# A change to a kernel

A Trainium2 kernel in raw Bass. Each change is traced through the code before it is run; then its result is given, and at the end why.

## The inputs

From the reference program:

~~~python
D_MODEL = 1024
BATCH = 1
SEQ = 512
DEPTH = 2
GRID_W = 64
CTX_LEN = 256
HEAD_DIM = 64
D_MIX = D_MODEL
A_HEADS = D_MIX // (2 * HEAD_DIM)
A_DIM = A_HEADS * HEAD_DIM
B_Q_HEADS = D_MIX // (2 * HEAD_DIM)
B_KV_HEADS = max(1, B_Q_HEADS // 4)
B_Q_DIM = B_Q_HEADS * HEAD_DIM
B_KV_DIM = B_KV_HEADS * HEAD_DIM
C_HEADS = D_MIX // HEAD_DIM
C_DIM = C_HEADS * HEAD_DIM
EVEN_SPLITS = (3 * A_DIM, A_DIM, A_HEADS, A_HEADS, A_HEADS, A_HEADS, B_Q_DIM, B_KV_DIM, B_KV_DIM)
IN_EVEN = sum(EVEN_SPLITS)
IN_ODD = 3 * C_DIM
SHORT_CONV = 3
DELTA_CHUNK = 64
Q_BLOCK = 128
NA_ROWS_MAX = 8
NA_COLS = 16
ROPE_THETA = 10000.0
N_EXPERTS = 16
EXPERT_FF = D_MODEL
EC_CAPACITY = 2
N_EVEN = (DEPTH + 1) // 2
N_ODD = DEPTH // 2
EPS = 1e-6
F32 = jnp.float32
kernel_name = 'hybrid_deltanet_gqa_natten_ecmoe_dit'
~~~

The reference program's inputs, by name, type and shape:

~~~text
x: float32 [1, 512, 1024]
c: float32 [1, 1024]
ctx: float32 [1, 256, 1024]
c_ctx: float32 [1024]
ada_w: float32 [2, 1024, 6144]
ada_b: float32 [2, 6144]
ln1_g: float32 [2, 1024]
ln2_g: float32 [2, 1024]
even_w_in: float32 [1, 1024, 2848]
even_conv_w: float32 [1, 3, 1536]
even_a_log: float32 [1, 2, 8]
even_dt_bias: float32 [1, 2, 8]
even_out_norm_g: float32 [1, 64]
even_q_norm_g: float32 [1, 64]
even_k_norm_g: float32 [1, 64]
even_w_out: float32 [1, 1024, 1024]
odd_w_in: float32 [1, 1024, 3072]
odd_rpb: float32 [1, 16, 15, 31]
odd_w_out: float32 [1, 1024, 1024]
router_w: float32 [2, 1024, 16]
expert_w_gate: float32 [2, 16, 1024, 1024]
expert_w_up: float32 [2, 16, 1024, 1024]
expert_w_down: float32 [2, 16, 1024, 1024]
final_norm_g: float32 [1024]
~~~

## The kernel

This version passes the check below. Parts that the changes do not touch are left out, as marked.

~~~python
from contextlib import ExitStack
import numpy as np
import concourse.bass as bass
from concourse import mybir
from concourse.alu_op_type import AluOpType as ALU
ACT = mybir.ActivationFunctionType
AX = mybir.AxisListType.X
F32 = mybir.dt.float32
P = 128
D = 1024
KT = D // P
CTX, LAT = 256, 512
TOK = CTX + LAT
CT, LT = CTX // P, LAT // P
NT = CT + LT
# ... lines 16 to 18 left out
NE = 16
CAP_L, CAP_C = 2 * LAT // NE, 2 * CTX // NE
EPS = 1e-6
# ... lines 22 to 24 left out
LO = CTX + PADL
# ... lines 26 to 112 left out
def build(nc, t, out):
    ctx = ExitStack()
    with ctx:
# ... lines 116 to 119 left out
        ps = ctx.enter_context(nc.psum_tensor("ps", [P, 8, 512], F32))
        hs = sb("h", NT * D)
        H = hs[:, :].rearrange("p (t d) -> p t d", t=NT)
# ... lines 123 to 129 left out
        MOD = modT_t[:, :].rearrange("p (l v i k) -> p l v i k", l=2, v=2, i=6)
# ... lines 131 to 135 left out
        SCALE = scale_t[:, :].rearrange("p (l w v k) -> p l w v k", l=2, w=2, v=2)
        stat_t = sb("stats", 32)
        eps_t = sb("eps", 2)
        EPSC, ONE = eps_t[:, 0:1], eps_t[:, 1:2]
# ... lines 140 to 148 left out
        hl_rows = nc.dram_tensor("hl_rows", [LAT, D], F32, kind="Internal").ap()
        hc_rows = nc.dram_tensor("hc_rows", [CTX, D], F32, kind="Internal").ap()
# ... lines 151 to 159 left out
        def landed(pe, u):
            pe.wait_ge(w_land[u % RING], 16 * (u // RING + 1 + (3 * NPAIR if u >= U_MOE[0] else 0)))
# ... lines 162 to 207 left out
        def gate_at(l, w, v):
            return GATE[:, w, v, :] if l == 0 else GATE[:, 0, w, :]
# ... lines 210 to 236 left out
        def ada_finish_dve(dve, l, rows):
            done = 2 * l + rows[0]
            dve.wait_ge(modT_mm, done + 1)
            for r in rows:
                for m in range(4):
                    for a in range(2):
                        src = ps[:, finish_bank(l, r), m * P:(m + 1) * P].rearrange("p (g b v) -> p g b v", g=2, b=2)
                        src = src[:, a, :, 0:2].rearrange("p b v -> p v b")
# ... lines 245 to 256 left out
        sq_ok = sem("sq_ok")
        rt_ok = sem("rt_ok")
        rc_ok = sem("rc_ok")
# ... lines 260 to 275 left out
        def norm_act(act, n, tiles, junk, ctx_too, w, A, ready, by_tile=False):
# ... lines 277 to 279 left out
            for i, tt in enumerate(tiles):
                ready(act, i)
                if i >= 2:
                    act.wait_ge(sq_ok, tiles0 + i - 1)
                nc.scalar.activation(junk[:, i % 2, :], H[:, tt, :], ACT.Square, accum_out=stat_t[:, tt:tt + 1]) \
                    .then_inc(sq_ok, 1)
                if by_tile:
                    act.wait_ge(sq_ok, tiles0 + i + 1)
                    nc.scalar.activation(stat_t[:, 8 + tt:9 + tt], stat_t[:, tt:tt + 1], ACT.Sqrt, bias=EPSC, scale=1.0 / D) \
                        .then_inc(rt_ok, 1)
            if not by_tile:
                act.wait_ge(sq_ok, tiles0 + len(tiles))
                act.wait_ge(dve_first, 1)
                nc.scalar.activation(stat_t[:, 8 + lo:8 + NT], stat_t[:, lo:NT], ACT.Sqrt,
                                     bias=EPSC, scale=1.0 / D).then_inc(rt_ok, 1)
# ... lines 295 to 297 left out
            for k in range(KT):
                act.wait_ge(tr_ok, KT * runs + k + 1)
                nc.scalar.activation(A[:, k, 0:CTX], ps[:, 2 * (k % 2) + 1, 0:CTX], ACT.Identity,
                                     scale=SCALE[:, int(n[-1]), w, 1, k:k + 1], bias=MOD[:, int(n[-1]), 1, 3 * w, k:k + 1]) \
                    .then_inc(ac_ok, 1)
        def norm_rows_dve(dve, n, tiles, xn):
            dve.wait_ge(rt_ok, roots_before(n) + 1)
            nc.vector.reciprocal(stat_t[:, 16 + tiles[0]:16 + NT], stat_t[:, 8 + tiles[0]:8 + NT]).then_inc(rc_ok, 1)
            dve.wait_ge(rc_ok, roots_before(n) + 1)
# ... lines 307 to 309 left out
        def norm_row_dve(dve, n, i, tt, xn):
            dve.wait_ge(rt_ok, roots_before(n) + i + 1)
            nc.vector.reciprocal(stat_t[:, 16 + tt:17 + tt], stat_t[:, 8 + tt:9 + tt]).then_inc(rc_ok, 1)
            dve.wait_ge(rc_ok, roots_before(n) + i + 1)
            nc.vector.tensor_scalar(xn[:, tt, :], H[:, tt, :], stat_t[:, 16 + tt:17 + tt], None, ALU.mult).then_inc(xn_ok, 1)
        def norm_dve(dve, n, w, A, by_column=False):
            runs, tiles0, ctx0 = before(n)
            dve.wait_ge(modT_ok, MODULATED[n])
            for k in range(KT):
                dve.wait_ge(tr_ok, KT * runs + k + 1)
                dst, src = A[:, k, LO:LO + LAT], ps[:, 2 * (k % 2), :]
                if by_column:
                    dst = dst.rearrange("p (c r) -> p r c", r=8)
                    src = src.rearrange("p (r c) -> p r c", r=8)
# ... lines 324 to 339 left out
        A = region(0, KT * AW, "p (k t) -> p k t", k=KT)
# ... lines 341 to 350 left out
        EG, EK, EGL, GLAST = small(3), small(4), small(5), small(6)
        SS, RS = small(7, 192), region(16096, 104)
        RSUM = RS[:, 0:48]
        NEGM = RS[:, 48:52]
        RINV = RS[:, 56:104]
# ... lines 356 to 414 left out
        def first_turned_act(act):
# ... lines 416 to 420 left out
            for k in range(KT):
                nc.scalar.activation(A[:, k, 0:CTX], A[:, k, 0:CTX], ACT.Identity,
                                     scale=SCALE[:, 0, 0, 1, k:k + 1], bias=MOD[:, 0, 1, 0, k:k + 1]).then_inc(ac_ok, 1)
# ... lines 424 to 463 left out
        def proj_act(act):
            gates_logs_act(act)
            for tt in range(NT):
# ... lines 467 to 471 left out
                nc.scalar.activation(SQJ[:, tt % 2, :], QKB[:, tt, :], ACT.Square).then_inc(head_sq, 1)
            act.wait_ge(head_ss, NT)
            nc.scalar.activation(SS[:, 64:124], SS[:, 0:60], ACT.Sqrt, bias=EPSC, scale=1.0 / HD).then_inc(head_rt, 1)
# ... lines 475 to 488 left out
        def gates_logs_dve(dve, step):
# ... lines 490 to 500 left out
            nc.vector.reciprocal(GB[:, :, :, 1, :], v4(TMPG)).then_inc(ab_beta, 1)
# ... lines 502 to 509 left out
        def gates_logs_act(act):
# ... lines 511 to 514 left out
            nc.scalar.activation(TMPE, TMPG, ACT.Exp, scale=-1.0).then_inc(ab_e, 1)
            nc.scalar.activation(ALOG, ALOG, ACT.Exp).then_inc(ab_e, 1)
            nc.scalar.activation(GB[:, :, :, 1, :], AB[:, :, :, 1, :], ACT.Exp, scale=-1.0).then_inc(ab_e, 1)
            act.wait_ge(ab_e, 4)
            nc.scalar.activation(TMPE, TMPE, ACT.Ln, bias=ONE).then_inc(ab_e, 1)
# ... lines 520 to 524 left out
        def gates_sums_pe(pe):
            pe.wait_ge(ab_la, 1)
            pe.wait_ge(masks_in, 16)
# ... lines 528 to 541 left out
        masks_in = sem("masks_in")
# ... lines 543 to 606 left out
        SCORES = ps[:, 0:3, :].rearrange("p b n -> p (b n)")
# ... lines 608 to 688 left out
        def gqa_dve(dve, step):
            def maxima(n):
# ... lines 691 to 693 left out
                for e in range(2):
                    i = 2 * (n % 2) + e
                    src = ps[:, 2 * e, 0:CTX] if short(n) else SCORES[:, TOK * e:TOK * e + TOK]
                    nc.vector.tensor_reduce(NEGM[:, i:i + 1], src, AX, ALU.max, negate=True).then_inc(gq_max, 1)
# ... lines 698 to 707 left out
            def inverse(tt):
                dve.wait_ge(gq_exp, exps(4 * tt + 4))
                sums = RSUM[:, 8 * tt:8 * tt + 8]
                if tt >= CT:
                    late = sums.rearrange("p (c e) -> p c e", e=2)[:, :, 0]
                    step(nc.vector.tensor_tensor(late, late, RINV[:, 8 * tt:8 * tt + 8].rearrange("p (c e) -> p c e", e=2)[:, :, 0],
                                                 ALU.add))
                nc.vector.reciprocal(RINV[:, 8 * tt:8 * tt + 8], sums).then_inc(gq_rinv, 1)
# ... lines 716 to 735 left out
        def gqa_act(act):
            def exponentials(n):
# ... lines 738 to 740 left out
                if short(n):
                    for e in range(2):
                        act.wait_ge(gq_max, at + e + 1)
                        nc.scalar.activation(PB[:, n % 2, e, 0:CTX], ps[:, 2 * e, 0:CTX], ACT.Exp, bias=NEGM[:, i + e:i + e + 1],
                                             accum_out=RSUM[:, at + e:at + e + 1]).then_inc(gq_exp, 1)
                    return
                act.wait_ge(gq_max, at + 1)
                nc.scalar.activation(PB[:, n % 2, 0, 0:512], ps[:, 0, :], ACT.Exp, bias=NEGM[:, i:i + 1],
                                     accum_out=RSUM[:, at:at + 1]).then_inc(gq_exp, 1)
                act.wait_ge(gq_max, at + 2)
                nc.scalar.activation(PB[:, n % 2, 1, :], SCORES[:, TOK:2 * TOK], ACT.Exp, bias=NEGM[:, i + 1:i + 2],
                                     accum_out=RSUM[:, at + 1:at + 2]).then_inc(gq_exp, 1)
                nc.scalar.activation(PB[:, n % 2, 0, 512:TOK], ps[:, 1, 0:256], ACT.Exp, bias=NEGM[:, i:i + 1],
                                     accum_out=RINV[:, at:at + 1]).then_inc(gq_exp, 1)
# ... lines 755 to 760 left out
            def inverses(tt):
# ... lines 762 to 907 left out
        ATB = region(5120, 2048, "p (b h n) -> p b h n", b=2, h=8)
# ... lines 909 to 970 left out
        def dnorm_act(act):
            act.wait_ge(cv_outd, AK // P)
            act.wait_ge(cv_outa, AK // P)
            for tt in range(NT):
                if tt >= 2:
                    act.wait_ge(head_ss, NT + tt - 1)
                nc.scalar.activation(DJ(tt), QKVT[:, tt, 0:AK].rearrange("p (w n) -> p w n", w=2), ACT.Square).then_inc(head_sq, 1)
        def dnorm_roots_act(act):
            act.wait_ge(head_ss, 2 * NT)
            nc.scalar.activation(DSS[:, 1, :], DSS[:, 0, :], ACT.Sqrt, bias=EPSC).then_inc(head_rt, 1)
# ... lines 981 to 1176 left out
        def decay_exp_act(act, n):
            act.wait_ge(dn_e, first_decay(n) + n + 1)
            nc.scalar.activation(DECAY(n), DECAY(n), ACT.Exp, scale=-1.0).then_inc(dn_e, 1)
# ... lines 1180 to 1189 left out
        def levels_act(act, g):
# ... lines 1191 to 1193 left out
            for t_ in range(2):
# ... lines 1195 to 1197 left out
                nc.scalar.activation(GT[32:64, t_, :], ps[32:64, LBANK[t_][0], :], ACT.Copy, scale=-1.0).then_inc(dn_la, 1)
# ... lines 1199 to 1206 left out
            for t_ in range(2):
# ... lines 1208 to 1214 left out
                nc.scalar.copy(w[32:64, 1, t_, :, 0:32], pair_psum(slice(32, 64), LBANK[t_][0], 1)).then_inc(dn_la, 1)
# ... lines 1216 to 1231 left out
        def chunk_act(act, i):
# ... lines 1233 to 1243 left out
            for h in range(8):
                last = nc.scalar.activation(DO[:, h, :], ps[:, 2 + i % 2, h * HD:(h + 1) * HD], ACT.Copy,
                                            scale=v4(EG)[:, tt, d, h:h + 1])
# ... lines 1247 to 1465 left out
        def dn_pool(pool):
            pool.wait_ge(masks_in, 32)
# ... lines 1468 to 1504 left out
        def decays_first(sp):
            sp.wait_ge(gq_pv, PAIRS)
            sp.wait_ge(gq_o, NT)
            sp.dma_start(AMASK, t["masks"].rearrange("p (d n) -> p d n", d=2)).then_inc(masks_in, 16)
# ... lines 1509 to 1522 left out
        def dn_sync(sp):
# ... lines 1524 to 1538 left out
            def back(i):
                if i >= 2:
                    sp.wait_ge(dn_cp, cp("av", i - 2))
                to = ATB[:, i % 2].rearrange("p h n -> p (h n)").rearrange("p (t n) -> p t n", t=2)
                if i < FIRST:
                    to = H[:, 2 + 2 * (i % 2):4 + 2 * (i % 2), 0:512]
# ... lines 1545 to 1581 left out
        def gated_square(act, n):
# ... lines 1583 to 1585 left out
            nc.scalar.activation(OJ[:, n % 2, :], YC[:, YORDER[n], 0:512], ACT.Square).then_inc(head_sq, 1)
# ... lines 1587 to 1661 left out
        def outproj_pe(pe, u0, tiles, ycols, mm_sem, ok_sem, base=0):
# ... lines 1663 to 1679 left out
        def outproj_dve(dve, l, u0, mm_sem, prod_sem, ok_sem, PROD, banks=(4, 5, 6, 7)):
            tiles, base = routed_tiles(l), OP0 * l
            n, last = 2 * len(tiles), len(tiles) - 1
            for j in range(n):
# ... lines 1684 to 1686 left out
                else:
                    dve.wait_ge(w_free, u0 + KT)
# ... lines 1689 to 1694 left out
                hh = H[:, tt, half * 512:half * 512 + 512]
                nc.vector.tensor_tensor(hh, hh, PROD[:, j % 4, :], ALU.add).then_inc(prod_sem, 1)
# ... lines 1697 to 1725 left out
        def route_turn_pe(pe, l, n, halves=(0, 1)):
# ... lines 1727 to 1733 left out
            for half in halves:
                for k in range(4):
                    tr = pe.transpose(ps[:, TURN_BANKS[l][half], k * P:(k + 1) * P], H[:, tt, cols(4 * half + k)], IDENT)
# ... lines 1737 to 1795 left out
        def route_act(act, l):
            root_table(act)
            for n, tt in enumerate(routed_tiles(l)):
                act.wait_ge(op_x, OP0 * l + 2 * n + 2)
                if n >= 2:
                    act.wait_ge(sq_ok, tiles_before(l) + n - 1)
                nc.scalar.activation(MJ[:, n % 2, :], H[:, tt, :], ACT.Square, accum_out=stat_t[:, tt:tt + 1]).then_inc(sq_ok, 1)
# ... lines 1803 to 1807 left out
                act.wait_ge(sq_ok, tiles_before(l) + n + 1)
                nc.scalar.activation(stat_t[:, 8 + tt:9 + tt], stat_t[:, tt:tt + 1], ACT.Sqrt, bias=EPSC, scale=1.0 / D) \
                    .then_inc(rt_ok, 1)
# ... lines 1811 to 1828 left out
        def route_root_dve(dve, l, n):
            tt = routed_tiles(l)[n]
            dve.wait_ge(rt_ok, tile_roots_before(l) + n + 1)
            nc.vector.reciprocal(stat_t[:, 16 + tt:17 + tt], stat_t[:, 8 + tt:9 + tt]).then_inc(rc_ok, 1)
        def route_rows_dve(dve, l, n):
            tt = routed_tiles(l)[n]
            dve.wait_ge(rc_ok, tile_roots_before(l) + n + 1)
            nc.vector.tensor_scalar(XM[:, tt, :], H[:, tt, :], stat_t[:, 16 + tt:17 + tt], None, ALU.mult).then_inc(xn_ok, 1)
# ... lines 1837 to 1841 left out
        def route_logits_dve(dve, l, n):
# ... lines 1843 to 1847 left out
            nc.vector.scalar_tensor_tensor(AFF[:, tt, :], LG[:, tt, :], stat_t[:, 16 + tt:17 + tt],
                                           CVEC[:, 1 if tt < CT else 0, :], ALU.mult, ALU.add).then_inc(rl_ok, 1)
        XM = region(0, NT * D, "p (t d) -> p t d", t=NT)
        MJ = region(13312, 2 * D, "p (b d) -> p b d", b=2)
        XP = region(6144, 1024, "p (k s) -> p k s", k=KT)
        XSC = region(7168, 512, "p (k s) -> p k s", k=KT)
        HID, HIDC = region(7680, D), region(8704, 512)
        HT = region(9728, 1024, "p (k s) -> p k s", k=KT)
        HTC = region(10752, 512, "p (k s) -> p k s", k=4)
        SIL, SILC = region(11264, D), region(12288, 512)
# ... lines 1858 to 1861 left out
        XG, XGC = region(13312, D), region(14336, D)
        YL = [region(18432, D), region(14336, D)]
        YC0 = region(15360, 512)
        GATEC = region(30144, 512)
        MORE = region(19456, 8 * D, "p (s j n) -> p s j n", s=4, j=2)
        LATE = [region(first, 2 * D, "p (j n) -> p j n", j=2) for first in (15360, 17408)] + [
            H[:, 0:2, :], region(0, 2 * D, "p (j n) -> p j n", j=2), GATE[:, 1]]
        apart = region(27648, D)
        LATE.append(bass.AP(apart.tensor, apart.offset, [apart.ap[0], [31137 - 27648, 2], [1, D]]))
# ... lines 1871 to 1873 left out
        PICKF = region(29768, 2 * CAP_L)
        PICKU = region(29896, CAP_L).bitcast(mybir.dt.uint32)
        TOKL, TOKC = (region(29960 + 8 * i, 8).bitcast(mybir.dt.uint32) for i in range(2))
        WSL, WSC = region(29976, 8), region(29984, 8)
# ... lines 1878 to 1886 left out
        h_mm, h_add = sem("h_mm"), sem("h_add")
# ... lines 1888 to 1890 left out
        BACK0 = 2 * NT
# ... lines 1892 to 1894 left out
        pair_sems = ("x_free x_mm xs sil hid ht_mm ht yl xsc htc yc got gotc stored addl addc back gatec").split()
        mp = {n: sem("mp_" + n) for n in pair_sems}
        NPAIR = NE // 2
# ... lines 1898 to 1910 left out
        def pick_act(act, l):
# ... lines 1912 to 1916 left out
            else:
                act.wait_ge(xn_ok, tiles_before(1) + LT)
                act.dma_start(xm_rows[(NT - 1) * P:NT * P, :], XM[:, NT - 1, :]).then_inc(mp["stored"], 16)
            act.wait_ge(mo["sidt"], l + 1)
            if l == 0:
                for e in range(2):
                    r = slice(2 * CAP_C * e, 2 * CAP_C * e + 2 * CAP_C)
                    nc.scalar.copy(WSC[r, :], ps[r, 5, C0 + e:C0 + NE:2])
            for e in range(2):
                r = slice(CAP_L * e, CAP_L * e + CAP_L)
                last = nc.scalar.copy(WSL[r, :], ps[r, 5, e:NE:2])
            last.then_inc(mo["ste"], 1)
        def pick_dve(dve, l, step):
# ... lines 1930 to 1937 left out
            step(nc.vector.reciprocal(MX[:, 2, t0:NT], MX[:, 1, t0:NT]))
# ... lines 1939 to 1963 left out
            if l == 0:
# ... lines 1965 to 1969 left out
                for n in range(2):
                    to = PICKF[C0:C0 + NE, (2 + n) * CAP_C:(3 + n) * CAP_C]
                    nc.vector.tensor_scalar(to, picks, 2.0, float(n), ALU.mult, ALU.add)
            nc.vector.tensor_copy(TOPS[0:NE, 0:CAP_L], TOPS[0:NE, CAP_L:2 * CAP_L]).then_inc(mo["sid"], 1)
            dve.wait_ge(mo["sidt"], l + 1)
            for e in range(2):
                r = slice(CAP_L * e, CAP_L * e + CAP_L)
                last = nc.vector.tensor_copy(TOKL[r, :], ps[r, 4, e:NE:2])
            last.then_inc(mo["sg"], 1)
            if l == 0:
                for e in range(2):
                    r = slice(CAP_C * e, CAP_C * e + CAP_C)
                    last = nc.vector.tensor_copy(TOKC[r, :], ps[r, 4, C0 + e:C0 + NE:2])
                last.then_inc(mo["sg"], 1)
            for e in range(2):
                r = slice(CAP_L * e, CAP_L * e + CAP_L)
# ... lines 1986 to 2000 left out
        TAKE = region(13312, 1024, "p (b j n) -> p b j n", b=2, j=LT)
        def slots_of_tokens(p):
            ids = IDS[p // 4][:, p % 4 * P:(p % 4 + 1) * P]
            for j in range(LT):
                last = nc.vector.tensor_scalar(TAKE[:, p % 2, j, :], ids, float(-CTX - P * j), PIDX, ALU.add, ALU.is_equal)
            last.then_inc(mp["xsc"], 1)
        def rows_sync(sp, l):
# ... lines 2008 to 2011 left out
            for n, i in enumerate(tiles):
                sp.wait_ge(op_x, OP0 * l + 2 * n + 2)
                if l == 0:
                    to = hc_rows[i * P:(i + 1) * P, :] if i < CT else hl_rows[(i - CT) * P:(i - CT + 1) * P, :]
                    sp.dma_start(to, H[:, i, :]).then_inc(mp["stored"], 16)
# ... lines 2017 to 2024 left out
            if l == 1:
                sp.wait_ge(mp["stored"], 16 * (2 * NT + LT))
                first_rows(sp, l, (11,))
        def turned(l, p):
            return 2 * p + 1 if l == 0 else 2 * NPAIR + p + 1
        def siluds(l, p):
            return 2 * p + 2 if l == 0 else 2 * NPAIR + p + 1
        def hidden(l, p, part):
            return 3 * p + part + 1 if l == 0 else 3 * NPAIR + 2 * p + part + 1
# ... lines 2034 to 2040 left out
        def landings(l, p, i, u0):
            n = 24 * p + i
            s = n % SLOTS[l]
            first = u0 // RING + 3 * NPAIR * l if s < 8 else 3 if s < 12 else 6
            return first + n // SLOTS[l] + 1
        def used(l, p, m):
            return 24 * (NPAIR * l + p) + 8 * m + 8
        BACK_BANKS = (0, 1, 6, 7)
        TOKEN_BANK = (6, 0)
        def moe_pe(pe, l, u0):
            def product(p, m, lat_src, ctx_src, bank, bank_c):
                for k in range(KT):
                    us = []
                    if m == 0 and k % 4 == 0:
                        pe.wait_ge(mp["xs"], 2 * (NPAIR * l + p) + (k // 4 + 1 if l == 0 else 2))
                    if m == 2 and k == 0:
                        pe.wait_ge(mp["ht"], 2 * NPAIR * l + 2 * p + 2)
# ... lines 2058 to 2064 stand in the diff
                        for g in range(0, P, wide):
                            e = g // 64
                            mm = pe.matmul(ps[g:g + wide, bank + n, :], lat_src[:, k, g:g + wide],
                                           us[e][:, n * 512:(n + 1) * 512], start=(k == 0), stop=(k == KT - 1))
                            if l == 1 and n == 1 and k % 2 == 1:
                                mm.then_inc(mp["x_free"], 1)
                    if l == 0:
                        if m == 0 and k == 0:
# ... lines 2073 to 2075 left out
                        for e in range(2):
                            for n in range(2):
# ... lines 2078 to 2080 left out
                                if n == 1 and k % 2 == 1:
                                    mm.then_inc(mp["x_free"], 1)
# ... lines 2083 to 2087 left out
            def turn_tokens(p):
                if l == 1 and p > 0:
                    pe.wait_ge(mp["xsc"], NPAIR + p)
                    for k in range(KT):
                        for j in range(LT):
                            mm = pe.matmul(ps[:, k // 4, k % 4 * P:(k % 4 + 1) * P], XM[:, CT + j, cols(k)], TAKE[:, p % 2, j, :],
                                           start=(j == 0), stop=(j == LT - 1))
                    mm.then_inc(mp["x_mm"], 1)
                    return
                pe.wait_ge(mp["got"], 16 * (NPAIR * l + p + 1))
# ... lines 2098 to 2105 left out
            def back_to_tokens(p, groups):
                for g in groups:
                    if 8 * p + g >= 4:
                        pe.wait_ge(h_add, BACK0 + 8 * p + g - 3)
                    j, half = g // 2, g % 2
                    pe.matmul(ps[:, 4 + g % 4, :], ONEHOT[:, j * P:(j + 1) * P], YL[l][:, half * 512:half * 512 + 512],
                              start=True, stop=True).then_inc(h_mm, 1)
            def last_back():
                for g in range(BACK0):
                    if g >= 4:
                        pe.wait_ge(h_add, g - 3)
                    j, half = g // 2, g % 2
                    if j < LT:
                        hot, y = ONEHOT0[:, j * P:(j + 1) * P], YL[0][:, half * 512:half * 512 + 512]
                    else:
                        c = 2 * P * (j - LT) + half
                        hot, y = ONEHOTC[:, c:c + 2 * P - 1:2], YC0
                    pe.matmul(ps[:, BACK_BANKS[g % 4], :], hot, y, start=True, stop=True).then_inc(h_mm, 1)
            def pair(p):
# ... lines 2125 to 2130 left out
                if p > 0:
                    pe.wait_ge(mp["yl"], NPAIR * l + p)
                    if l == 0:
                        pe.wait_ge(mp["yc"], p)
                    else:
                        back_to_tokens(p - 1, range(4))
                product(p, 1, XP, rows_c, 2, 5)
                if l == 1 and p > 0:
                    back_to_tokens(p - 1, range(4, 8))
                if p + 1 < NPAIR:
# ... lines 2141 to 2153 left out
            pe.wait_ge(mo["ste"], l + 1)
            pe.wait_ge(mo["sg_all"], l + 1)
            pe.wait_ge(gate_ok, 6)
            turn_tokens(0)
            for p in range(NPAIR):
                pair(p)
            pe.wait_ge(mp["yl"], NPAIR * (l + 1))
            if l == 0:
# ... lines 2162 to 2168 stand in the diff
                    act.wait_ge(mp["x_mm"], turned(l, p) + 1)
                    for k in range(KT):
                        last = nc.scalar.activation(XSC[:, k, :], ps[:, 4, k * 64:(k + 1) * 64], ACT.Identity,
                                                    scale=SCALE[:, 0, 1, 1, k:k + 1], bias=MOD[:, 0, 1, 3, k:k + 1])
                    last.then_inc(mp["xsc"], 1)
            tokens(0)
            for p in range(NPAIR):
                act.wait_ge(mp["x_free"], used(l, p, 0))
# ... lines 2177 to 2179 left out
                if l == 0 and p == NPAIR - 1:
                    act.wait_ge(mp["addl"], 32 * p)
                    act.dma_start(H[:, CT:NT, :], hl_rows.rearrange("(t p) d -> p t d", p=P)).then_inc(mp["back"], 16)
                    act.wait_ge(mp["addc"], 32 * p)
                    act.dma_start(H[:, 0:CT, :], hc_rows.rearrange("(t p) d -> p t d", p=P)).then_inc(mp["back"], 16)
# ... lines 2185 to 2188 left out
                if p + 1 < NPAIR:
                    tokens(p + 1)
        def moe_dve(dve, l, u0, step):
# ... lines 2192 to 2198 left out
            def added(p, groups):
                for g in groups:
                    dve.wait_ge(h_mm, BACK0 + 8 * p + g + 1)
                    hh = H[:, CT + g // 2, g % 2 * 512:g % 2 * 512 + 512]
                    nc.vector.tensor_tensor(hh, ps[:, 4 + g % 4, :], hh, ALU.add).then_inc(h_add, 1)
            def last_added():
                dve.wait_ge(mp["back"], 32)
                for g in range(BACK0):
                    tt, half = LATENTS_FIRST[g // 2], g % 2
                    dve.wait_ge(h_mm, g + 1)
                    hh = H[:, tt, half * 512:half * 512 + 512]
                    nc.vector.tensor_tensor(hh, ps[:, BACK_BANKS[g % 4], :], hh, ALU.add).then_inc(h_add, 1)
# ... lines 2211 to 2224 left out
            for p in range(NPAIR):
                if l == 1 and p > 0:
                    added(p - 1, range(4))
                if l == 1 and p == 0:
                    dve.wait_ge(mp["htc"], NPAIR + 1)
                    for n in range(2):
                        step(nc.vector.tensor_copy(IDS[n], ps[:, 6 + n, :]))
                if l == 1 and p + 1 < NPAIR:
                    slots_of_tokens(p + 1)
                dve.wait_ge(mp["sil"], siluds(l, p))
                dve.wait_ge(mp["x_free"], used(l, p, 1))
                for half in range(2):
                    c = slice(512 * half, 512 * half + 512)
# ... lines 2238 to 2242 left out
                if p + 1 < NPAIR:
                    tokens(p + 1)
                if l == 1:
                    if p > 0:
                        added(p - 1, range(4, 8))
                    step(nc.vector.tensor_scalar(ONEHOT, COUNT, TOKF[:, p:p + 1], None, ALU.is_equal))
                if l == 0 and p == NPAIR - 1:
                    last_onehots()
                dve.wait_ge(mp["x_free"], used(l, p, 2))
                if p == 0:
                    dve.wait_ge(mo["ste"], l + 1)
# ... lines 2254 to 2259 stand in the diff
                if l == 0:
                    if p == 0:
# ... lines 2262 to 2270 stand in the diff
                return bass.IndirectOffsetOnAxis(ap=picks, axis=0)
            def gather(p):
                pool.indirect_dma_start(XG, None, xm_rows, at(TOKL[:, p:p + 1])).then_inc(mp["got"], 16)
                if l == 0:
                    if p == 0:
                        pool.wait_ge(mo["sg"], 2)
                    pool.indirect_dma_start(XGC[0:64], None, xm_rows, at(TOKC[0:64, p:p + 1])).then_inc(mp["gotc"], 16)
            if l == 0:
                pool.wait_ge(op_x, 1)
                for g in range(4):
                    r, c = slice(32 * g, 32 * g + 32), slice(512 * (g % 2), 512 * (g % 2) + 512)
                    nc.gpsimd.tensor_copy(GATEC[r], GATE[r, 1, 1, c]).then_inc(mp["gatec"], 1)
                pool.wait_ge(mp["gatec"], 4)
            pool.wait_ge(mp["stored"], 16 * (2 * NT if l == 0 else 2 * NT + LT))
            pool.wait_ge(mo["sg"], 2 * l + 1)
            gather(0)
            for p in range(NPAIR):
                if l == 0 and p + 1 < NPAIR:
                    pool.wait_ge(mp["x_mm"], turned(l, p) + (1 if l == 0 else 0))
                    gather(p + 1)
                if l == 1 or p == NPAIR - 1:
                    continue
# ... lines 2293 to 2295 left out
                for e in range(2):
                    r = slice(CAP_L * e, CAP_L * e + CAP_L)
                    pool.wait_ge(mp["yl"], done + 1) if e == 0 else pool.wait_ge(mp["addl"], 32 * done + 16)
                    pool.indirect_dma_start(hl_rows, at(TOKH[0:CAP_L, 2 * p + e:2 * p + e + 1]), YL[l][r], None, compute_op=ALU.add) \
                        .then_inc(mp["addl"], 16)
                    r = slice(2 * CAP_C * e, 2 * CAP_C * e + 2 * CAP_C)
                    pool.wait_ge(mp["yc"], p + 1) if e == 0 else pool.wait_ge(mp["addc"], 32 * p + 16)
# ... lines 2303 to 2314 stand in the diff
        def moe_sync(sp, l):
# ... lines 2316 to 2324 stand in the diff
                    sp.wait_ge(mp["x_free"], x0 + i + p * 24)
                    expert_rows(sp, l, bass.ds(p + i // 24, 1), i % 24, i)
            for i in range(n, 24):
                sp.wait_ge(mp["x_free"], x0 + 24 * (NPAIR - 1) + i)
                expert_rows(sp, l, slice(NPAIR - 1, NPAIR), i, i)
        U_MOE = [len(stream), 0]
        assert U_MOE[0] % RING == 0
        all_out, end_ok, fin_in = sem("all_out"), sem("end_ok"), sem("fin_in")
        OP0 = 2 * NT
        U_OQ, U_OK, U_OV, U_OUT1 = (len(stream) + KT * i for i in range(4))
        for kind in ("oq", "ok", "wv", "wout1"):
            for c in range(KT):
                add(kind, c)
        U_MOE[1] = len(stream)
        AO = region(0, KT * AW, "p (k t) -> p k t", k=KT)
        QO = region(7168, KT * LAT, "p (c t) -> p c t", c=KT)
        KO = region(15360, KT * AW, "p (c t) -> p c t", c=KT)
        VO = region(22528, 7 * D, "p (m n) -> p m n", m=7)
        XNO = region(22528, NT * D, "p (t d) -> p t d", t=NT)
        OJUNK = region(15360, 2 * D, "p (b d) -> p b d", b=2)
# ... lines 2345 to 2350 left out
        OSUM, OINV, ONEG = region(30720, 64), region(30784, 64), region(30848, 4)
        FING = rows_t[:, 0:D]
# ... lines 2353 to 2355 left out
        UNITS = KT * LT
# ... lines 2357 to 2404 left out
        def oproj_act(act):
            for c in range(KT):
                act.wait_ge(w_free, U_OQ + c + 1)
                nc.scalar.activation(QO[:, c, :], ps[:, c % 4, :], ACT.Copy, scale=HD ** -0.5).then_inc(o_ac, 1)
# ... lines 2409 to 2433 left out
        def oatt_pe(pe):
            pe.wait_ge(o_da, KT + len(VTILES))
            pe.wait_ge(o_ac, KT + len(VTILES))
            def scores(n):
                if n >= 2:
                    pe.wait_ge(gq_exp, GX + 2 * n - 2)
                c, j = n // LT, n % LT
# ... lines 2441 to 2453 left out
            def values(n):
                c, j = n // LT, n % LT
# ... lines 2456 to 2466 left out
            def spread(c, n):
                pe.wait_ge(gq_rinv, R0 + c + 1)
                pe.wait_ge(gq_pta, G1 + n)
                for j in range(LT):
# ... lines 2471 to 2477 left out
            for n in range(UNITS):
                c, j = n // LT, n % LT
# ... lines 2480 to 2491 left out
        def oatt_dve(dve, step):
# ... lines 2493 to 2497 left out
            def inverse(c):
                dve.wait_ge(gq_exp, GX + 8 * c + 8)
                nc.vector.reciprocal(OINV[:, 8 * c:8 * c + 8], OSUM[:, 8 * c:8 * c + 8]).then_inc(gq_rinv, 1)
            def heads_out(c):
                dve.wait_ge(hd_rb, R0 + c + 1)
                dve.wait_ge(gq_pv, G1 + LT * c + LT)
# ... lines 2504 to 2506 left out
            for n in range(UNITS):
                c, j = n // LT, n % LT
# ... lines 2509 to 2529 left out
        def oatt_act(act):
# ... lines 2531 to 2541 left out
            for n in range(UNITS):
                c, j = n // LT, n % LT
# ... lines 2544 to 2546 left out
                for e in range(2):
                    b = 2 * (n % 2) + e
                    nc.scalar.activation(OP[:, n % 2, e, :], ps[:, b, :], ACT.Exp, bias=ONEG[:, b:b + 1],
                                         accum_out=OSUM[:, 2 * n + e:2 * n + e + 1]).then_inc(gq_exp, 1)
# ... lines 2551 to 2572 left out
        def odd_act(act):
            norm_act(act, "n1_1", LATENTS_FIRST, region(7168, 2 * D, "p (b d) -> p b d", b=2), True, 0, AO,
                     lambda act, i: act.wait_ge(h_add, 2 * i + 2), by_tile=True)
            oproj_act(act)
            oatt_act(act)
        def odd_pool(pool):
            pool.wait_ge(h_add, BACK0)
            for c in range(KT):
                if c >= 2:
                    pool.wait_ge(oa_add, LT * (c - 1))
# ... lines 2583 to 2605 stand in the diff
            for u in range(lo, hi):
                kind, args = stream[u]
                if u >= RING:
                    sp.wait_ge(w_free, u - RING + 1)
                slot, sig = ring[:, u % RING, :], w_land[u % RING]
                if kind == "ada":
                    l, n = args
                    sp.dma_start(slot, ada_unit(l, n)[0]).then_inc(sig, 16)
# ... lines 2614 to 2618 left out
                    if (l, n) == (0, 1):
                        sp.dma_start(H[:, 0:CT, :], t["ctx"].rearrange("(t p) d -> p t d", p=P)).then_inc(x_in, 16)
                        sp.dma_start(H[:, CT:NT, :], t["x"].rearrange("(t p) d -> p t d", p=P)).then_inc(x_in, 16)
                elif kind == "blk":
# ... lines 2623 to 2625 left out
                    if (b, k2) == (0, 3):
                        sp.dma_start(MSUM, t["masks"].rearrange("p (d n) -> p d n", d=2)) \
                            .then_inc(masks_in, 16)
# ... lines 2629 to 2634 left out
                        sp.dma_start(ROPE, t["rope"].rearrange("p (t w c) -> p t w c", t=LT, w=2)).then_inc(qtp_load, 16)
# ... lines 2636 to 2649 left out
        def _(sp):
# ... lines 2651 to 2653 left out
            stream_units(sp, 0, U_OUT0)
            for b in range(1, len(DECAYS)):
                decays_out(sp, b)
            dn_sync(sp)
            stream_units(sp, U_OUT0 + 1, U_OUT0 + 2)
            rows_sync(sp, 0)
            moe_sync(sp, 0)
            sp.wait_ge(mp["x_free"], 24 * NPAIR)
# ... lines 2662 to 2671 stand in the diff
            for n in range(0, 16, 2):
                landed(pe, ada_at(0, n))
                landed(pe, ada_at(0, n + 1))
                ada_matmuls(pe, 0, n, 4)
                ada_matmuls(pe, 0, n + 1, 4)
                for k in FIRST_TURNS.get(n, ()):
                    first_turn_pe(pe, k)
            ada_finish_pe(pe, 0, (0,))
# ... lines 2680 to 2694 left out
        def _(dve):
            step = Chain(dve, dve_step)
            nc.vector.memset(EPSC, EPS)
# ... lines 2698 to 2747 left out
        def _(pool):
# ... lines 2749 to 2758 left out
            pool.dma_start(H[:, 0:CT, :], t["ctx"].rearrange("(t p) d -> p t d", p=P)).then_inc(h_back, 16)
# ... lines 2760 to 2762 left out
            pool.dma_start(H[:, CT:NT, :], t["x"].rearrange("(t p) d -> p t d", p=P)).then_inc(h_late, 16)
# ... lines 2764 to 2768 left out
            pool.dma_start(FING, t["fin_g"].partition_broadcast(P)).then_inc(fin_in, 16)
            moe_pool(pool, 1)
def kernel(**inputs):
# ... lines 2772 to 2776 left out
    out = nc.dram_tensor("out", [LAT, D], F32, kind="ExternalOutput").ap()
    build(nc, t, out)
    result = _run(nc, [arrays], core_ids=[0])
    return result.results[0]["out"].reshape(1, LAT, D)
~~~

## The check

Each version is built for the chip and then run in the instruction-level simulator with its race detector on. The run must end, and the outputs must be finite and agree with the reference within bounds. A version can fail by a data race, a semaphore race, a deadlock, NaN or inf, wrong values, a read of memory that it has not written, or a refusal by the build. The simulator fills memory that was never written with NaN and refuses most reads of bytes that still belong to an earlier tile.

## Change 1, to the kernel above

~~~diff
--- before.py
+++ after.py
@@ -2058,7 +2058,8 @@
                     for e in range(2):
                         i = 8 * m + k // 2 * 2 + e
                         rows, land = place(l, 24 * p + i)
-                        pe.wait_ge(land, 16 * landings(l, p, i, u0))
+                        late = l == 1 and p == NPAIR - 1 and i >= 22 and k % 2 == 1
+                        pe.wait_ge(land, 16 * (landings(l, p, i, u0) + (1 if late else 0)))
                         us.append(rows[:, k % 2, :])
                     wide = 32 if l == 0 else 64
                     for n in range(2):
@@ -2162,7 +2163,9 @@
                 pe.wait_ge(mp["yc"], NPAIR)
                 last_back()
             else:
-                back_to_tokens(NPAIR - 1, range(8))
+                back_to_tokens(NPAIR - 1, range(1))
+                pe.wait_ge(mp["yl"], 2 * NPAIR + 1)
+                back_to_tokens(NPAIR - 1, range(1, 8))
         def moe_act(act, l, u0):
             def tokens(p):
                 if l == 0:
@@ -2254,6 +2257,12 @@
                 elif l == 0:
                     dve.wait_ge(mp["addl"], 32 * (NPAIR * l + p))
                     dve.wait_ge(mp["addc"], 32 * p)
+                if l == 1 and p == NPAIR - 1:
+                    for half in range(2):
+                        c = slice(512 * half, 512 * half + 512)
+                        nc.vector.scalar_tensor_tensor(YL[1][:, c], ps[:, 2 + half, :], WSL[:, p:p + 1], gate_at(1, 1, 0)[:, c],
+                                                       ALU.mult, ALU.mult).then_inc(mp["yl"], 1)
+                    continue
                 nc.vector.scalar_tensor_tensor(YL[l].rearrange("p (b n) -> p b n", b=2), ps[:, 2:4, :], WSL[:, p:p + 1],
                                                gate_at(l, 1, 0).rearrange("p (b n) -> p b n", b=2), ALU.mult, ALU.mult) \
                     .then_inc(mp["yl"], 1)
@@ -2262,9 +2271,7 @@
                         dve.wait_ge(mp["gatec"], 4)
                     nc.vector.scalar_tensor_tensor(YC0, ps[:, 5, :], WSC[:, p:p + 1], GATEC, ALU.mult, ALU.mult) \
                         .then_inc(mp["yc"], 1)
-            if l == 1:
-                added(NPAIR - 1, range(8))
-            else:
+            if l == 0:
                 last_added()
         def moe_pool(pool, l):
             def at(picks):
@@ -2303,12 +2310,12 @@
                     pool.indirect_dma_start(hc_rows.rearrange("t (n d) -> (t n) d", n=2),
                                             at(TOKX[0:2 * CAP_C, 2 * p + e:2 * p + e + 1]), YC0[r], None,
                                             compute_op=ALU.add).then_inc(mp["addc"], 16)
-        def expert_rows(sp, l, p, i, n):
+        def expert_rows(sp, l, p, i, n, j=slice(0, 2)):
             name = ("expert_w_gate", "expert_w_up", "expert_w_down")[i // 8]
             src = t[name][l].rearrange("(q e) (k r j) n -> q e k r j n", e=2, r=P, j=2)
             to, land = place(l, n)
             src = src[p, i % 2, i // 2 % 4, :, :, :].rearrange("q r j n -> (q r) j n")
-            sp.dma_start(to, src).then_inc(land, 16)
+            sp.dma_start(to[:, j, :], src[:, j, :]).then_inc(land, 16)
         def first_rows(sp, l, slots):
             for i in slots:
                 expert_rows(sp, l, slice(0, 1), i, i)
@@ -2316,9 +2323,13 @@
             n = SLOTS[l]
             x0 = 24 * NPAIR * l + 1 - n
             if l == 1:
-                for m in range(n, 24 * NPAIR):
+                for m in range(n, 24 * NPAIR - 2):
                     sp.wait_ge(mp["x_free"], x0 + m)
                     expert_rows(sp, l, slice(m // 24, m // 24 + 1), m % 24, m)
+                for j in range(2):
+                    for m in range(24 * NPAIR - 2, 24 * NPAIR):
+                        sp.wait_ge(mp["x_free"], x0 + m)
+                        expert_rows(sp, l, slice(NPAIR - 1, NPAIR), m % 24, m, slice(j, j + 1))
                 return
             with sp.Fori(0, NPAIR - 1) as p:
                 for i in range(n, n + 24):
@@ -2583,23 +2594,56 @@
                 pool.dma_start(BIAS[:, c % 2].rearrange("p k (e n) -> p k e n", e=2),
                                t["bias"][:, :, 2 * c:2 * c + 2, :].rearrange("k p e n -> p k e n")).then_inc(o_bias[c % 2], 16)
         FIN = region(0, LT * D, "p (t d) -> p t d", t=LT)
+        FIRST_ADD = BACK0 + 8 * (NPAIR - 1)
+        FIRST_ROOT = 2 * NT + LT + 1
         def final_act(act):
             root_table(act)
-            for i in range(LT):
-                act.wait_ge(h_add, BACK0 + 8 * (NPAIR - 1) + 2 * i + 2)
-                if i >= 2:
-                    act.wait_ge(sq_ok, 3 * NT + LT + i - 1)
+            for i in range(LT - 1):
+                act.wait_ge(h_add, FIRST_ADD + 2 * i + 2)
                 nc.scalar.activation(OJUNK[:, i % 2, :], H[:, CT + i, :], ACT.Square, accum_out=stat_t[:, i:i + 1]) \
                     .then_inc(sq_ok, 1)
-            act.wait_ge(sq_ok, 3 * NT + 2 * LT)
-            nc.scalar.activation(stat_t[:, 8:8 + LT], stat_t[:, 0:LT], ACT.Sqrt, bias=EPSC, scale=1.0 / D).then_inc(rt_ok, 1)
+                act.wait_ge(sq_ok, 3 * NT + LT + i + 1)
+                nc.scalar.activation(stat_t[:, 8 + i:9 + i], stat_t[:, i:i + 1], ACT.Sqrt, bias=EPSC, scale=1.0 / D) \
+                    .then_inc(rt_ok, 1)
+            i = LT - 1
+            for half in range(2):
+                act.wait_ge(h_add, FIRST_ADD + 2 * i + half + 1)
+                nc.scalar.activation(OJUNK[:, half, 0:512], H[:, NT - 1, half * 512:half * 512 + 512], ACT.Square,
+                                     scale=1.0 / 32.0, accum_out=stat_t[:, i + half:i + half + 1]).then_inc(sq_ok, 1)
+            act.wait_ge(sq_ok, 3 * NT + 2 * LT + 1)
+            act.wait_ge(rc_ok, FIRST_ROOT + 3)
+            nc.scalar.activation(stat_t[:, 8 + i:9 + i], stat_t[:, i + 1:i + 2], ACT.Sqrt, bias=stat_t[:, 5:6],
+                                 scale=1.0).then_inc(rt_ok, 1)
+        def final_inverse_dve(dve, i):
+            dve.wait_ge(rt_ok, FIRST_ROOT + i + 1)
+            nc.vector.reciprocal(stat_t[:, 16 + i:17 + i], stat_t[:, 8 + i:9 + i]).then_inc(rc_ok, 1)
+        def final_added_dve(dve, g):
+            dve.wait_ge(h_mm, FIRST_ADD + g + 1)
+            hh = H[:, CT + g // 2, g % 2 * 512:g % 2 * 512 + 512]
+            nc.vector.tensor_tensor(hh, ps[:, 4 + g % 4, :], hh, ALU.add).then_inc(h_add, 1)
+        def final_scaled_dve(dve, i, inverses):
+            dve.wait_ge(rc_ok, FIRST_ROOT + inverses)
+            nc.vector.scalar_tensor_tensor(FIN[:, i, :], H[:, CT + i, :], stat_t[:, 16 + i:17 + i], FING,
+                                           ALU.mult, ALU.mult).then_inc(end_ok, 1)
         def final_dve(dve):
-            dve.wait_ge(rt_ok, 2 * NT + LT + 2)
             dve.wait_ge(fin_in, 16)
-            nc.vector.reciprocal(stat_t[:, 16:16 + LT], stat_t[:, 8:8 + LT]).then_inc(rc_ok, 1)
-            dve.wait_ge(rc_ok, 2 * NT + LT + 2)
-            for i in range(LT):
-                nc.vector.scalar_tensor_tensor(FIN[:, i, :], H[:, CT + i, :], stat_t[:, 16 + i:17 + i], FING,
+            for g in range(6):
+                final_added_dve(dve, g)
+            final_inverse_dve(dve, 0)
+            final_added_dve(dve, 6)
+            final_scaled_dve(dve, 0, 1)
+            final_added_dve(dve, 7)
+            final_inverse_dve(dve, 1)
+            dve.wait_ge(sq_ok, 3 * NT + 2 * LT)
+            nc.vector.tensor_scalar(stat_t[:, 5:6], stat_t[:, LT - 1:LT], EPS, None, ALU.add).then_inc(rc_ok, 1)
+            final_scaled_dve(dve, 1, 2)
+            final_inverse_dve(dve, 2)
+            final_scaled_dve(dve, 2, 4)
+            final_inverse_dve(dve, 3)
+            dve.wait_ge(rc_ok, FIRST_ROOT + 5)
+            for half in range(2):
+                c = slice(512 * half, 512 * half + 512)
+                nc.vector.scalar_tensor_tensor(FIN[:, 3, c], H[:, NT - 1, c], stat_t[:, 19:20], FING[:, c],
                                                ALU.mult, ALU.mult).then_inc(end_ok, 1)
         block = ctx.enter_context(nc.Block())
         def stream_units(sp, lo, hi):
@@ -2662,10 +2706,14 @@
             stream_units(sp, U_MOE[0], len(stream))
             rows_sync(sp, 1)
             moe_sync(sp, 1)
-            for i in range(LT):
+            for i in range(LT - 1):
                 sp.wait_ge(end_ok, i + 1)
                 sp.dma_start(out[i * P:(i + 1) * P, :], FIN[:, i, :]).then_inc(all_out, 16)
-            sp.wait_ge(all_out, 16 * LT)
+            for half in range(2):
+                c = slice(512 * half, 512 * half + 512)
+                sp.wait_ge(end_ok, LT + half)
+                sp.dma_start(out[3 * P:4 * P, c], FIN[:, 3, c]).then_inc(all_out, 16)
+            sp.wait_ge(all_out, 16 * (LT + 1))
         @block.tensor
         def _(pe):
             pe.wait_ge(act_first, 1)
~~~

### Trace

1. The diff in order.
 - `moe_pe.product`: the wait on `land` gains one increment for `l == 1`, `p == 7`, `i >= 22`, odd `k`.
 - End of `moe_pe`: group 0 runs after `yl` 16, then a wait for 17, then groups 1 to 7.
 - `moe_dve`: the last `YL[1]` product splits into two 512-column halves, from banks 2 and 3. The closing `added` leaves for `final_dve`.
 - `expert_rows` and `moe_sync`: a `j` slice; the last two units (m = 190, 191) become two DMAs each.
 - `final_act`, `final_dve`: roots per tile, the last tile by halves; `stat_t` columns 3, 4, 5; `sq_ok`, `rt_ok`, `rc_ok`, `end_ok`.
 - `sync`: the last output tile is stored in two halves; `all_out` becomes 80.

2. Root counters. NT = 6, LT = 4, so `FIRST_ROOT` = 17 and the old wait on 18 shows 17 as the total before. ACT raises `rt_ok` to 18, 19, 20 for tiles 0 to 2 and 21 for the last. `final_inverse_dve(i)` waits for 18 + i, which matches. DVE raises `rc_ok` in order: inverse 0 gives 18, inverse 1 gives 19, the `tensor_scalar` gives 20, inverse 2 gives 21, inverse 3 gives 22. The waits are 18, 19, 21 and 22, and ACT's `FIRST_ROOT + 3` is 20. All agree.

3. Square counters. The base is 3*NT + LT = 22. Tiles 0 to 2 give 23, 24, 25 and the halves give 26, 27. DVE waits for 26 before reading column 3, and ACT waits for 27 before reading column 4. Values: scale 1/32 squared is 1/1024, column 5 is half 0 plus EPS, and the root adds column 4 through `scale=1.0`. The sum equals mean square plus EPS. Does `OJUNK` slot 0 get overwritten early by tile 2 or by half 0? Each earlier square is waited for in `sq_ok` before its root, so it is complete.

4. Column 5 of `stat_t` is newly written by DVE. Its last earlier users are the routing root and square of tile 5, and DVE has waited on that tile's `rt_ok` since. The bias operand is a [128,1] SBUF column with a written value, ordered by `rc_ok` 20.

5. Does the interleaving deadlock? `FIRST_ADD` = 12 + 56 = 68. DVE adds groups 0 to 5, then waits for root 18, which needs `h_add` 70: already reached. Group 6 needs the PE, whose bank wait there is `h_add` 68 + 3. Group 7 needs 68 + 4. Root 19 needs `h_add` 72 and root 20 needs 74. The wait for `sq_ok` 26 needs half 0 of the last tile, `h_add` 75, reached after group 6. The last root needs 76, reached after group 7. No cycle. The moved `fin_in` wait depends on a DMA issued before `moe_pool(pool, 1)`; the waits just before it (lines 2764 to 2768) are left out.

6. `YL[1]` halves. PE waits for `yl` 16 (half 0), runs group 0 on columns 0 to 511, then waits for 17 before group 1 on columns 512 to 1023. Could the overwrite meet older readers of pair 6? `added(p - 1, range(4, 8))` has consumed the `h_mm` of those matmuls first. Banks 2 and 3 follow `x_free` at `used(l, p, 2)`, so the matmuls into them are finished.

7. `FIN` tiles 0 and 1 lie on `region(0, 2 * D)`, a weight slot of `LATE`. Group 0's matmul follows all expert products on PE; the Trainium skill's TensorE page states that matmuls complete in program order, so DVE's wait on `h_mm` covers their reads. `OJUNK` at 15360 overlaps another `LATE` slot, and `h_add` carries the same order to ACT.

8. Outputs. `end_ok` is 1, 2, 3 after tiles 0 to 2, then 4 and 5; `sp` waits for 1, 2, 3, 4, 5. Five stores make 80 and only the total is waited for. H halves read by the last products follow `h_add` through `rt_ok` 21 and `rc_ok` 22.

9. The split loads. The loop runs `for j in range(2)` outside `for m in range(190, 192)`. SP issues 190 j=0, 191 j=0, 190 j=1, 191 j=1. Each `expert_rows` ends with `.then_inc(land, 16)`, and `land` comes from `place(l, n)` with the same n, so both halves of unit 190 increment one semaphore, and both halves of 191 another. Does anything keep the second half from being issued before the first lands? The only waits are `sp.wait_ge(mp["x_free"], x0 + m)`. With 18 slots (eight, four in `MORE`, six in `LATE`), x0 is 192 + 1 - 18 = 175, so these are 365 and 366. The j=0 pass has already met them, and the j=1 pass repeats the same values. No wait on `land` stands there.

10. The readers. For m = 2 of pair 7, `i = 16 + k // 2 * 2 + e` is 22 or 23 at k = 6 and 7. At k = 6 PE waits for `16 * landings`, where only the j=0 half should be counted, and reads `rows[:, 0, :]`. At k = 7 it waits for 16 more. Can the k = 6 wait be met by increments of the j=1 DMA? The Trainium skill's DMA page says that a DMA's +16 comes as separate engine increments, and that with two DMAs in flight on one semaphore the wait for the first can pass before it has fully landed, since the second's early increments fill the count. It also says that completion is not FIFO per issuing engine. So the intermediate threshold can be met by a mixture of both transfers, and the reads of row 0 are then not ordered after their write. The k = 7 wait asks for the full total and is sound.

11. Could another line close it? The unprinted body of `place` could give distinct semaphores only if it knew `j`, and it is called as `place(l, n)`. Earlier multi-DMA counters such as `all_out` or `mp["stored"]` show total waits in the printed lines, and reused slots are reissued only after `x_free`, which follows the reader's wait. The new threshold is the one that stands between two unordered increments.

12. Weighing: the final stage counts and values agree, and no deadlock shows. The remaining fault is the intermediate wait on `land` for units 190 and 191. It is present on every schedule as an ambiguous wait, while a stale read would only be possible. The forecast is that the race detector reports a semaphore race there.

Verdict before the run: it fails with a semaphore race (chance of passing: 22 in 100).

### Result

The version failed with a semaphore race.

~~~text
SemaphoreRace: PE (I-11288) waits for semaphore $175 row_land0 >= 272, which can be met by SP (I-1178) (incremented it to 272) and also by SP (I-1182) (incremented it to 288): on hardware the wait may pass after either.
~~~

## Trying a fix

Steps 9 and 10 found it: `row_land0` is `land` of a split unit; 272 is the threshold at k = 6, I-1178 is the j=0 load and I-1182 the j=1 load. The j=1 halves need another semaphore; none is free, so `mp["stored"]`, finished by then, counts them.

~~~diff
--- before.py
+++ after.py
@@ -2060,5 +2060,8 @@
                         rows, land = place(l, 24 * p + i)
                         late = l == 1 and p == NPAIR - 1 and i >= 22 and k % 2 == 1
-                        pe.wait_ge(land, 16 * (landings(l, p, i, u0) + (1 if late else 0)))
+                        if late:
+                            pe.wait_ge(mp["stored"], 16 * (2 * NT + LT + 2))
+                        else:
+                            pe.wait_ge(land, 16 * landings(l, p, i, u0))
                         us.append(rows[:, k % 2, :])
                     wide = 32 if l == 0 else 64
@@ -2316,5 +2319,5 @@
             to, land = place(l, n)
             src = src[p, i % 2, i // 2 % 4, :, :, :].rearrange("q r j n -> (q r) j n")
-            sp.dma_start(to[:, j, :], src[:, j, :]).then_inc(land, 16)
+            sp.dma_start(to[:, j, :], src[:, j, :]).then_inc(mp["stored"] if j.start == 1 else land, 16)
         def first_rows(sp, l, slots):
             for i in slots:
~~~

At k = 6 only the j=0 load can meet the wait on `land`. `rows_sync(sp, 1)` waits for `stored` 16 * (2 * NT + LT) = 256 before `moe_sync`, so the two j=1 loads are ordered after every earlier increment; PE asks for 288, the total. The risks are a left-out later use of `stored`, which is unlikely after that wait, and a fault in the final stage that the first message hid. Chance of passing: 82 in 100.

The patched version passed the check.

The run confirms that a count apart from `land` for the second halves is enough; the patched version was not run on a chip. It cures the fault: PE trusts full totals only, and both units' waits stand before the k = 7 matmuls anyway, so no overlap is given up. "none is free" has no printed support. That 256 is all that `stored` had counted rests partly on left-out lines, as does its having no later use.

## Why change 1 failed

The deciding rule comes from the Trainium skill's DMA page: with two DMAs in flight on one semaphore, the second's early increments can fill the count that a wait for the first expects. A chip could therefore read a stale `rows[:, 0, :]` (not run).

Before the change each unit was one DMA, and its slot's next load stood behind `x_free`, which follows the PE's wait on `land`. Every threshold there was a full total.

The trace in hindsight. The forecast was right, and by the real cause. Steps 9 and 10 decided it.

Step 9 is false in "With 18 slots" and "x0 is 192 + 1 - 18 = 175, so these are 365 and 366". `SLOTS` is left out, so the sum was a guess. Eighteen slots would give unit 190 the threshold 16 * (3 + 10 + 1) = 224. The reported 272 fits fourteen: 190 // 14 = 13, 190 % 14 = 8, and 3 + 13 + 1 = 17. Then x0 is 179 and the thresholds are 369 and 370. The argument does not depend on it, since both passes repeat the thresholds.

Step 11 rested on the unprinted `place`; the message settles that both DMAs share `row_land0`. The final stage, which steps 2, 3, 5, 6 and 8 count, was not what failed: the patched version keeps it, changes only the landing counts, and passes.

To carry over. When two DMAs raise the same semaphore, such as the halves of one split load, check every wait that counts the first but not the second: it is sound only if something orders the second DMA's issue after that wait or after the first's landing.
